# Transformer block: modulation, projections, attention with top-k, MLP

A Trainium2 kernel in raw Bass, and a series of changes to it. Each change is traced through the code, then its result is given.

The kernel runs one transformer block as a chain of stages: `modulation`, `projection`, `values`, `attention`, `output` and `mlp`. Each stage opens its own block, in which every engine has its own instruction stream, and `dram_tensor` buffers carry intermediate results between stages. In `projection`, the tensor engine accumulates each 128 by 512 unit in one of four `ps` banks from high and low parts of weights and activations; the scalar engine writes the scaled result to `ev_hi`, the vector engine writes the remainder to `ev_lo`, and the sync engine stores both from four rotating slots. The first two weight tiles are done group by group while the activations are prepared, and the other 24 are done in pairs by `Fori` loops, except that the gpsimd, scalar and vector engines do the last pair after theirs. Order between engines, and between dependent instructions of one engine, comes from explicit semaphores: compute instructions post 1 and DMAs post 16.

## The inputs

The reference program's inputs, by name, type and shape:

~~~text
x: float32 [1, 2048, 1024]
c: float32 [1, 1024]
norm1_g: float32 [1, 1024]
norm2_g: float32 [1, 1024]
w_ada: float32 [1, 1024, 6144]
b_ada: float32 [1, 6144]
w_in: float32 [1, 1024, 3280]
lam_q1: float32 [1, 64]
lam_k1: float32 [1, 64]
lam_q2: float32 [1, 64]
lam_k2: float32 [1, 64]
subln_g: float32 [1, 128]
w_out: float32 [1, 1024, 1024]
w_ff1: float32 [1, 1024, 4096]
w_ff2: float32 [1, 4096, 1024]
final_g: float32 [1024]
~~~

## The kernel

This version passes the check below. Parts that the changes do not touch are left out, as marked.

~~~python
import math
from contextlib import ExitStack
import concourse.bass as bass
from concourse import mybir
F32 = mybir.dt.float32
F32R = mybir.dt.float32r
I32 = mybir.dt.int32
U8 = mybir.dt.uint8
ALU = mybir.AluOpType
ACT = mybir.ActivationFunctionType
AX = mybir.AxisListType
P = 128
SEQ = 2048
DM = 1024
KT = DM // P
FF = 4 * DM
NB = SEQ // P
GT = 512
NG = SEQ // GT
DH = 64
A_HEADS, B_HEADS, I_HEADS = 4, 8, 16
N_IN = 3280
CT = (N_IN + P - 1) // P
LAST_COLS = N_IN - (CT - 1) * P
R_AQ, R_AK, R_AV, R_BQ, R_BK, R_BV, R_IQ, R_IK, R_IW = 0, 512, 1024, 1536, 2048, 2112, 2176, 3200, 3264
TOPK = min(256, SEQ // 4)
EPS = 1e-6
LAM_INIT = 0.8 - 0.6 * math.exp(0.0)
BIG = 1e30
SLOPE_A = [2.0 ** (-8.0 * (h + 1) / A_HEADS) for h in range(A_HEADS)]
SLOPE_B = [2.0 ** (-8.0 * (h + 1) / B_HEADS) for h in range(B_HEADS)]
IW_SCALE = (I_HEADS * DH) ** -0.5
TOPK_ROUNDS = 24
SHIFT_EXP = -12.0 * math.log(2.0)
def bc(ap, n=P):
    return ap.partition_broadcast(n)
class Scratch:
    def __init__(self, nc):
        def t(name, shape):
            return nc.dram_tensor("dram_" + name, shape, F32, kind="Internal").ap()
# ... lines 41 to 47 left out
class Keep:
    def __init__(self, nc, ctx):
        def sb(name, shape, dt=F32):
            return ctx.enter_context(nc.sbuf_tensor(name, shape, dt))
# ... lines 52 to 54 left out
def modulation(nc, keep, scr, c, norm1_g, norm2_g, w_ada, b_ada, lam_q1, lam_k1, lam_q2, lam_k2):
    EC = 6 * DM // GT
    w_view = w_ada[0].rearrange("(p k) e -> p k e", k=KT)
    with ExitStack() as ctx:
        def sb(name, shape, dt=F32):
            return ctx.enter_context(nc.sbuf_tensor(name, shape, dt))
        def sem(name):
            return ctx.enter_context(nc.semaphore(name))
        WB = 3
# ... lines 64 to 76 left out
        acc = ctx.enter_context(nc.psum_tensor("ada_psum", [P, 4, GT], F32))
        cps = ctx.enter_context(nc.psum_tensor("col_psum", [P, GT], F32))
# ... lines 79 to 91 left out
        s_keep = sem("s_keep")
        with nc.Block() as block:
            @block.sync
            def _(sp):
                sp.dma_start(ccol[:], c.rearrange("o (p k) -> p (o k)", k=KT)).then_inc(s_in, 16)
                for n, x in enumerate((lam_q1, lam_k1, lam_q2, lam_k2)):
                    sp.dma_start(lamt[:, n, :], bc(x[0])).then_inc(s_in, 16)
                for e in range(EC):
                    if e >= WB:
                        sp.wait_ge(s_mm, e - WB + 1)
                    sp.dma_start(w[:, e % WB], w_view[:, :, e * GT:(e + 1) * GT]).then_inc(s_w[e % WB], 16)
                    if e == 1:
                        sp.dma_start(bias[:], bc(b_ada[0])).then_inc(s_gain, 16)
                        sp.dma_start(gn[:, 0, :], bc(norm1_g[0])).then_inc(s_gain, 16)
                        sp.dma_start(gn[:, 1, :], bc(norm2_g[0])).then_inc(s_gain, 16)
                sp.wait_ge(s_mod, EC)
                sp.dma_start(scr.gates[0:1, :], mod[0:1, 2, :]).then_inc(s_gate, 16)
                sp.dma_start(scr.gates[1:2, :], mod[0:1, 5, :]).then_inc(s_gate, 16)
                sp.wait_ge(s_gate, 32)
            @block.gpsimd
            def _(pool):
                nc.gpsimd.memset(keep.ident[:], 0.0).then_inc(s_id, 1)
                pool.wait_ge(s_id, 1)
                nc.gpsimd.affine_select(out=keep.ident[:], in_=keep.ident[:], compare_op=ALU.not_equal,
                                        fill=1.0, base=0, pattern=[[-1, P]], channel_multiplier=1).then_inc(s_id, 1)
            @block.scalar
            def _(act):
                act.wait_ge(s_in, 16 * 5)
                nc.scalar.activation(ecol[:], ccol[:], ACT.Exp, scale=-1.0).then_inc(s_exp, 1)
                act.wait_ge(s_lam, 2)
                nc.scalar.activation(lams[:, 2:4], lams[:, 0:2], ACT.Exp).then_inc(s_exp, 1)
            @block.vector
            def _(dve):
                step = [0]
                def then(ins):
                    step[0] += 1
                    ins.then_inc(s_v, 1)
                    dve.wait_ge(s_v, step[0])
                nc.vector.memset(ones[:], 1.0)
                dve.wait_ge(s_exp, 1)
                then(nc.vector.tensor_scalar(ecol[:], ecol[:], 1.0, None, ALU.add))
                then(nc.vector.reciprocal(ecol[:], ecol[:]))
                then(nc.vector.tensor_tensor(cond[:], ccol[:], ecol[:], ALU.mult))
                for k in range(KT):
                    last = nc.vector.tensor_scalar(condb[:, k, :], ones[:], cond[:, k:k + 1], None, ALU.mult)
                last.then_inc(s_cond, 1)
                for n in range(2):
                    nc.vector.tensor_tensor_reduce(out=lamj[:], in0=lamt[:, 2 * n, :], in1=lamt[:, 2 * n + 1, :],
                                                   scale=1.0, scalar=0.0, op0=ALU.mult, op1=ALU.add,
                                                   accum_out=lams[:, n:n + 1]).then_inc(s_lam, 1)
                    dve.wait_ge(s_lam, n + 1)
                dve.wait_ge(s_exp, 2)
                nc.vector.scalar_tensor_tensor(out=keep.neg_lam[:], in0=lams[:, 3:4], scalar=-LAM_INIT,
                                               in1=lams[:, 2:3], op0=ALU.add, op1=ALU.subtract).then_inc(s_keep, 1)
                dve.wait_ge(s_gain, 16 * 3)
                for e in range(EC):
                    dve.wait_ge(s_mm, e + 1)
                    nc.vector.tensor_tensor(mod[:, e // 2, (e % 2) * GT:(e % 2 + 1) * GT], acc[:, e % 4, :],
                                            bias[:, e * GT:(e + 1) * GT], ALU.add).then_inc(s_mod, 1)
                dve.wait_ge(s_mod, EC)
                for n, m in enumerate((1, 4)):
                    nc.vector.scalar_tensor_tensor(out=rows[:, n, :], in0=mod[:, m, :], scalar=1.0, in1=gn[:, n, :],
                                                   op0=ALU.add, op1=ALU.mult).then_inc(s_rows, 1)
                dve.wait_ge(s_cps, 1)
                nc.vector.tensor_copy(keep.cols[:], cps[:, 0:4 * KT].rearrange("p (a k) -> p a k", a=4)).then_inc(s_keep, 1)
            @block.tensor
            def _(pe):
                pe.wait_ge(s_cond, 1)
                for e in range(EC):
                    pe.wait_ge(s_w[e % WB], 16 * (e // WB + 1))
                    if e >= 4:
                        pe.wait_ge(s_mod, e - 3)
                    for k in range(KT):
                        mm = nc.tensor.matmul(acc[:, e % 4, :], condb[:, k, :], w[:, e % WB, k, :],
                                              start=(k == 0), stop=(k == KT - 1))
                    mm.then_inc(s_mm, 1)
                pe.wait_ge(s_rows, 2)
                for a, row in enumerate((rows[0:1, 0, :], mod[0:1, 0, :], rows[0:1, 1, :], mod[0:1, 3, :])):
                    for k in range(KT):
                        mm = nc.tensor.matmul(cps[:, a * KT + k:a * KT + k + 1], row[:, k * P:(k + 1) * P],
                                              ones[0:1, 0:1], start=True, stop=True)
                mm.then_inc(s_cps, 1)
def projection(nc, keep, scr, x, w_in):
    w_view = w_in[0].rearrange("(k p) e -> p k e", p=P)
    x_view = x[0].rearrange("(g t p) d -> g p t d", p=P, t=GT // P)
    TG = GT // P
    EV = 4
    with ExitStack() as ctx:
        def sb(name, shape, dt=F32):
            return ctx.enter_context(nc.sbuf_tensor(name, shape, dt))
        def sem(name):
            return ctx.enter_context(nc.semaphore(name))
# ... lines 184 to 197 left out
        tps = ctx.enter_context(nc.psum_tensor("tps", [P, 4, GT], F32))
        ps = ctx.enter_context(nc.psum_tensor("ps", [P, 4, GT], F32))
# ... lines 200 to 218 left out
        s_v = sem("s_dve_step1")
        first = [(g, t) for g in range(NG) for t in range(2)]
        U = 2 * NG
        with nc.Block() as block:
            @block.gpsimd
            def _(pool):
                for t in range(2):
                    pool.dma_start(w_raw[:, t], w_view[:, :, t * P:(t + 1) * P]).then_inc(s_w[t], 16)
                with pool.Fori(1, CT // 2 - 1) as pair:
                    for t in range(2):
                        pool.wait_ge(s_whi, 2 * pair + t - 1)
                        pool.wait_ge(s_wlo, 2 * pair + t - 1)
                        pool.dma_start(w_raw[:, t], w_view[:, :, bass.ds(pair * (2 * P) + t * P, P)]).then_inc(s_w[t], 16)
                for t in range(2):
                    cols = P if t == 0 else LAST_COLS
                    tile = CT - 2 + t
                    pool.wait_ge(s_whi, tile - 1)
                    pool.wait_ge(s_wlo, tile - 1)
                    pool.dma_start(w_raw[:, t, :, 0:cols],
                                   w_view[:, :, tile * P:tile * P + cols]).then_inc(s_w[t], 16)
            def store(sp, n, row, col, done):
                sp.wait_ge(s_elo, done)
                for part, dst in ((ev_hi, scr.proj_hi), (ev_lo, scr.proj_lo)):
                    rows = bass.ds(row, P)
                    sp.dma_start(dst[rows, col:col + GT], part[:, n % EV, :].bitcast(F32)).then_inc(s_st[n % EV], 16)
            @block.sync
            def _(sp):
                for g in range(NG):
                    if g:
                        sp.wait_ge(s_tp, KT * g)
                    sp.dma_start(xt[:], x_view[g]).then_inc(s_x, 16)
                    for n in (2 * g, 2 * g + 1):
                        store(sp, n, first[n][1] * P, first[n][0] * GT, n + 1)
                with sp.Fori(1, CT // 2) as pair:
                    rows = [sp.snap(pair * (2 * P) + t * P) for t in range(2)]
                    done = [sp.snap(pair * U + n + 1) for n in range(U)]
                    for n in range(U):
                        store(sp, n, rows[n // NG], n % NG * GT, done[n])
                for n in range(EV):
                    sp.wait_ge(s_st[n], 32 * (CT * NG // EV))
            @block.scalar
            def _(act):
                def split_w(t, n):
                    act.wait_ge(s_w[t], 16 * n)
                    return nc.scalar.activation(w_hi[:, t], w_raw[:, t], ACT.Copy)
                def evac(n, tile, done, reuse):
                    act.wait_ge(s_mm, done)
                    if reuse is not None:
                        act.wait_ge(s_st[n % EV], reuse)
                    nc.scalar.activation(ev_hi[:, n % EV, :], ps[:, n % 4, :], ACT.Copy,
                                         scale=cur[:, tile:tile + 1]).then_inc(s_ehi, 1)
                for g in range(NG):
                    act.wait_ge(s_x, 16 * (g + 1))
                    for t in range(TG):
                        if g or t:
                            act.wait_ge(s_ss, g * TG + t)
                        nc.scalar.activation(junk[:], xt[:, t, :], ACT.Square,
                                             accum_out=ss[:, g * TG + t:g * TG + t + 1]).then_inc(s_ss, 1)
                    act.wait_ge(s_var, g + 1)
                    cols = slice(g * TG, (g + 1) * TG)
                    nc.scalar.activation(rstd[:, cols], rstd[:, cols], ACT.Sqrt).then_inc(s_std, 1)
                    if g == 0:
                        for t in range(2):
                            split_w(t, 1).then_inc(s_whi, 1)
                        act.wait_ge(s_cur, 2)
                    for k in range(KT):
                        act.wait_ge(s_u, g * KT + k + 1)
                        nc.scalar.activation(ht_hi[:, k, g * GT:(g + 1) * GT], u[:, k % 2, :], ACT.Copy).then_inc(s_hh, 1)
                    for n in (2 * g, 2 * g + 1):
                        evac(n, n % 2, n + 1, 32 * (n // EV) if n >= EV else None)
                def units(pair, last):
                    for n in range(U):
                        if n % NG == 0:
                            act.wait_ge(s_cur, pair * 2 + n // NG + 1)
                        evac(n, n // NG, pair * U + n + 1, pair * (U // EV * 32) + (n // EV) * 32)
                        if n == 0:
                            split_w(1, pair + 1).then_inc(s_whi, 1)
                        if n == NG and not last:
                            split_w(0, pair + 2).then_inc(s_whi, 1)
                split_w(0, 2).then_inc(s_whi, 1)
                with act.Fori(1, CT // 2 - 1) as pair:
                    units(pair, False)
                units(CT // 2 - 1, True)
            @block.vector
            def _(dve):
                def split_w(t, hi, done=None):
                    dve.wait_ge(s_whi, hi)
                    nc.vector.tensor_tensor(w_lo[:, t], w_raw[:, t], w_hi[:, t].bitcast(F32),
                                            ALU.subtract).then_inc(s_wlo, 1)
                    if done is not None:
                        dve.wait_ge(s_elo, done)
                    nc.vector.tensor_copy(cur[:, t:t + 1], scale[:, bass.ds(hi - 1, 1)]).then_inc(s_cur, 1)
                    dve.wait_ge(s_cur, hi)
                def evac(n, tile, done):
                    dve.wait_ge(s_ehi, done)
                    nc.vector.scalar_tensor_tensor(out=ev_lo[:, n % EV, :], in0=ps[:, n % 4, :],
                                                   scalar=cur[:, tile:tile + 1],
                                                   in1=ev_hi[:, n % EV, :].bitcast(F32),
                                                   op0=ALU.mult, op1=ALU.subtract).then_inc(s_elo, 1)
                nc.vector.memset(scale[:], 1.0).then_inc(s_v, 1)
                dve.wait_ge(s_v, 1)
                for h in range(A_HEADS):
                    nc.vector.memset(scale[:, R_AQ // P + h:R_AQ // P + h + 1], DH ** -0.5 / SLOPE_A[h])
                for h in range(B_HEADS):
                    t, r = R_BQ // P + h // 2, DH * (h % 2)
                    nc.vector.memset(scale[r:r + DH, t:t + 1], DH ** -0.5 / SLOPE_B[h])
                nc.vector.memset(scale[DH:P, CT - 1:CT], IW_SCALE).then_inc(s_sc, 1)
                dve.wait_ge(s_sc, 1)
                for g in range(NG):
                    cols = slice(g * TG, (g + 1) * TG)
                    dve.wait_ge(s_ss, (g + 1) * TG)
# ... lines 330 to 347 left out
                                                    keep.cols[:, 1, k:k + 1], ALU.mult, ALU.add).then_inc(s_u, 1)
                        if k:
                            dve.wait_ge(s_hh, n)
                            nc.vector.tensor_tensor(ht_lo[:, k - 1, g * GT:(g + 1) * GT], u[:, (k - 1) % 2, :],
                                                    ht_hi[:, k - 1, g * GT:(g + 1) * GT].bitcast(F32),
                                                    ALU.subtract).then_inc(s_hl, 1)
                    for n in (2 * g, 2 * g + 1):
                        evac(n, n % 2, n + 1)
                def units(pair, last):
                    for n in range(U):
                        evac(n, n // NG, pair * U + n + 1)
                        if n == 0:
                            split_w(1, pair * 2 + 2, pair * U + 1)
                        if n == NG and not last:
                            split_w(0, pair * 2 + 3, pair * U + NG + 1)
                split_w(0, 3, U)
                with dve.Fori(1, CT // 2 - 1) as pair:
                    units(pair, False)
                units(CT // 2 - 1, True)
            @block.tensor
            def _(pe):
                def unit(n, t, g):
                    i = 0
                    for k in range(KT):
                        for a, b in ((w_hi, ht_hi), (w_hi, ht_lo), (w_lo, ht_hi)):
                            mm = nc.tensor.matmul(ps[:, n % 4, :], a[:, t, k, :], b[:, k, g * GT:(g + 1) * GT],
                                                  start=(i == 0), stop=(i == 3 * KT - 1))
                            i += 1
                    mm.then_inc(s_mm, 1)
                for g in range(NG):
                    pe.wait_ge(s_xn, TG * (g + 1))
                    for k in range(KT):
                        n = g * KT + k
                        if n >= 4:
                            pe.wait_ge(s_u, n - 3)
                        for t in range(TG):
                            tr = nc.tensor.transpose(tps[:, k % 4, t * P:(t + 1) * P], xt[:, t, k * P:(k + 1) * P],
                                                     keep.ident[:])
                        tr.then_inc(s_tp, 1)
                    pe.wait_ge(s_hl, KT * (g + 1))
                    pe.wait_ge(s_wlo, 2)
                    for n in (2 * g, 2 * g + 1):
                        if n >= 4:
                            pe.wait_ge(s_elo, n - 3)
                        unit(n, first[n][1], g)
                with pe.Fori(1, CT // 2) as pair:
                    for n in range(U):
                        t, g = n // NG, n % NG
                        if g == 0:
                            pe.wait_ge(s_wlo, pair * 2 + t + 1)
                        pe.wait_ge(s_elo, pair * U + n - 3)
                        unit(n, t, g)
def values(nc, keep, scr, va, vb, iw):
    TG = GT // P
    with ExitStack() as ctx:
        def sb(name, shape, dt=F32):
            return ctx.enter_context(nc.sbuf_tensor(name, shape, dt))
        def sem(name):
            return ctx.enter_context(nc.semaphore(name))
# ... lines 407 to 409 left out
        ps = ctx.enter_context(nc.psum_tensor("v_psum", [P, 4, GT], F32))
        ps2 = ctx.enter_context(nc.psum_tensor("w_psum", [P, 4, GT], F32))
# ... lines 412 to 416 left out
        with nc.Block() as block:
            @block.sync
            def _(sp):
                for g in range(NG):
                    if g >= 2:
                        sp.wait_ge(s_mm, (g - 1) * TG)
                    for part, src in enumerate((scr.proj_hi, scr.proj_lo)):
                        tok = slice(g * GT, (g + 1) * GT)
                        sp.dma_start(av[:, g % 2, part].bitcast(F32),
                                     src[R_AV:R_AV + 512, tok].rearrange("(c p) t -> p c t", p=P)).then_inc(s_in[g % 2], 16)
                        sp.dma_start(bw[:, g % 2, part, 0].bitcast(F32), src[R_BV:R_BV + DH, tok]).then_inc(s_in[g % 2], 16)
                        sp.dma_start(bw[0:I_HEADS, g % 2, part, 1].bitcast(F32),
                                     src[R_IW:R_IW + I_HEADS, tok]).then_inc(s_in[g % 2], 16)
            @block.scalar
            def _(act):
                nc.scalar.activation(ident_r[:], keep.ident[:], ACT.Copy).then_inc(s_id, 1)
                for n in range(NB):
                    act.wait_ge(s_mm, n + 1)
                    nc.scalar.activation(va[:, n, :], ps[:, n % 4, :], ACT.Copy).then_inc(s_va, 1)
            @block.vector
            def _(dve):
                for n in range(NB):
                    dve.wait_ge(s_mm, n + 1)
                    nc.vector.tensor_copy(vb[:, n, :], ps2[:, n % 4, 0:DH]).then_inc(s_vb, 1)
                    nc.vector.tensor_copy(iw[:, n, :], ps2[:, n % 4, DH:DH + I_HEADS]).then_inc(s_vb, 1)
            @block.tensor
            def _(pe):
                pe.wait_ge(s_id, 1)
                for n in range(NB):
                    g, t = n // TG, n % TG
                    if t == 0:
                        pe.wait_ge(s_in[g % 2], 96 * (g // 2 + 1))
                    if n >= 4:
                        pe.wait_ge(s_va, n - 3)
                        pe.wait_ge(s_vb, 2 * (n - 3))
                    tok = slice(t * P, (t + 1) * P)
                    first = True
                    for c in range(4):
                        for part in range(2):
                            nc.tensor.matmul(ps[:, n % 4, c * P:(c + 1) * P], av[:, g % 2, part, c, tok], ident_r[:],
                                             start=first, stop=part == 1, skip_group_check=True)
                            first = False
                    first = True
                    for what, rows in ((0, DH), (1, I_HEADS)):
                        for part in range(2):
                            mm = nc.tensor.matmul(ps2[:, n % 4, what * DH:what * DH + rows],
                                                  bw[0:rows, g % 2, part, what, tok], ident_r[0:rows, 0:rows],
                                                  start=first, stop=part == 1, skip_group_check=True)
                            first = False
                    mm.then_inc(s_mm, 1)
def output(nc, keep, scr, x, subln_g, w_out):
    with ExitStack() as ctx:
        def sb(name, shape, dt=F32):
            return ctx.enter_context(nc.sbuf_tensor(name, shape, dt))
        def sem(name):
            return ctx.enter_context(nc.semaphore(name))
# ... lines 473 to 490 left out
        mps = ctx.enter_context(nc.psum_tensor("mps", [P, DM], F32))
        hps = ctx.enter_context(nc.psum_tensor("hps", [P, DM], F32))
        ops = ctx.enter_context(nc.psum_tensor("ops", [P, 2, DM], F32))
# ... lines 494 to 517 left out
        with nc.Block() as block:
            @block.sync
            def _(sp):
                sp.dma_start(g1[:], bc(scr.gates[0])).then_inc(s_c, 16)
                sp.dma_start(gcol[:, 0:1], subln_g[0].rearrange("(p o) -> p o", o=1)).then_inc(s_c, 16)
                for k in range(KT):
                    if k >= 2:
                        sp.wait_ge(s_wl, k - 1)
                    sp.dma_start(wo_raw[:, k % 2, :], w_out[0, k * P:(k + 1) * P, :]).then_inc(s_w[k % 2], 16)
                def load(slot, row):
                    sp.dma_start(mix[:, slot], scr.mix[bass.ds(row, P), :]).then_inc(s_in[slot], 16)
                    sp.dma_start(xin[:, slot], x[0, bass.ds(row, P), :]).then_inc(s_in[slot], 16)
                def store(slot, done, row):
                    sp.wait_ge(s_xn, done)
                    sp.dma_start(scr.x1[bass.ds(row, P), :], x1[:, slot]).then_inc(s_so[slot], 16)
                    sp.wait_ge(s_hl, done)
                    sp.dma_start(scr.h2_hi[bass.ds(row, P), :], h_hi[:, slot].rearrange("p k t -> p (k t)").bitcast(F32)).then_inc(s_so[slot], 16)
                    sp.dma_start(scr.h2_lo[bass.ds(row, P), :], h_lo[:, slot].rearrange("p k t -> p (k t)").bitcast(F32)).then_inc(s_so[slot], 16)
                for i in range(2):
                    load(i, i * P)
                with sp.Fori(0, NB // 2 - 1) as pair:
                    for slot in range(2):
                        row = sp.snap(pair * (2 * P) + slot * P)
                        ahead = sp.snap(pair * (2 * P) + (slot + 2) * P)
                        done = sp.snap(pair * 2 + slot + 1)
                        store(slot, done, row)
                        load(slot, ahead)
                for slot in range(2):
                    store(slot, NB - 1 + slot, (NB - 2 + slot) * P)
                for slot in range(2):
                    sp.wait_ge(s_so[slot], 48 * (NB // 2))
            @block.scalar
            def _(act):
                for k in range(KT):
                    act.wait_ge(s_w[k % 2], 16 * (k // 2 + 1))
                    nc.scalar.activation(wo_hi[:, k, :], wo_raw[:, k % 2, :], ACT.Copy).then_inc(s_wh, 1)
                def tile(i, slot, first):
                    act.wait_ge(s_q, i + 1)
                    nc.scalar.activation(st[:, 6:8, :], st[:, 4:6, :], ACT.Sqrt).then_inc(s_r, 1)
                    act.wait_ge(s_mu, i + 1)
                    if not first:
                        act.wait_ge(s_o, i)
                    nc.scalar.activation(mt_hi[:], ut[:, 0, :].rearrange("p (k t) -> p k t", k=KT), ACT.Copy).then_inc(s_mh, 1)
                    act.wait_ge(s_x1, i + 1)
                    nc.scalar.activation(junk[:], x1[:, slot], ACT.Square, accum_out=ss[:, 0:1]).then_inc(s_ss, 1)
                    act.wait_ge(s_var, i + 1)
                    nc.scalar.activation(ss[:, 2:3], ss[:, 1:2], ACT.Sqrt).then_inc(s_std, 1)
                    act.wait_ge(s_hu, i + 1)
                    store_free(act, i, slot)
                    nc.scalar.activation(h_hi[:, slot], ut[:, 1, :].rearrange("p (k t) -> p k t", k=KT), ACT.Copy).then_inc(s_hh, 1)
                def store_free(eng, i, slot):
                    if isinstance(i, int):
                        if i >= 2:
                            eng.wait_ge(s_so[slot], 48 * (i // 2))
                    else:
                        eng.wait_ge(s_so[slot], (i - slot) * 24)
                tile(0, 0, True)
                tile(1, 1, False)
                with act.Fori(1, NB // 2) as pair:
                    for slot in range(2):
                        tile(pair * 2 + slot, slot, False)
            @block.vector
            def _(dve):
# ... lines 581 to 587 left out
                STEPS = 16
                def tile(i, slot, first):
                    step[0] = 0
                    def then(ins):
                        step[0] += 1
                        ins.then_inc(s_v, 1)
                        dve.wait_ge(s_v, i * STEPS + step[0])
                    dve.wait_ge(s_in[slot], (i - slot) * 16 + 32)
                    heads = mix[:, slot, 0:512].rearrange("p (h d) -> p h d", h=4)
                    then(nc.vector.tensor_reduce(st[:, 0, :], heads, AX.X, ALU.max))
# ... lines 598 to 636 left out
                    if not first:
                        dve.wait_ge(s_ht, i)
                    nc.vector.tensor_scalar(xn[:], x1[:, slot], ss[:, 3:4], None, ALU.mult).then_inc(s_xn, 1)
                    dve.wait_ge(s_ht, i + 1)
                    if not first:
# ... lines 642 to 657 left out
            def _(pe):
                pe.wait_ge(s_wl, KT)
                def tile(i, slot, first):
                    pe.wait_ge(s_m, i + 1)
                    if not first:
# ... lines 663 to 689 left out
def mlp(nc, keep, scr, w_ff1, w_ff2, final_g, out):
    HALF = SEQ // 2
    HT = HALF // P
    FC = 2 * P
    NF = FC // P
    CH = FF // FC
    UN = NF * (HALF // GT)
    w1_view = w_ff1[0].rearrange("(k p) f -> p k f", p=P)
    with ExitStack() as ctx:
        def sb(name, shape, dt=F32):
            return ctx.enter_context(nc.sbuf_tensor(name, shape, dt))
        def sem(name):
            return ctx.enter_context(nc.semaphore(name))
# ... lines 703 to 720 left out
        p1 = ctx.enter_context(nc.psum_tensor("p1", [P, 4, GT], F32))
        p2 = ctx.enter_context(nc.psum_tensor("p2", [P, 2, DM], F32))
# ... lines 723 to 746 left out
        with nc.Block() as block:
            @block.sync
            def _(sp):
                def load_w1(n, at):
                    if not (isinstance(n, int) and n == 0):
                        sp.wait_ge(s_w1l, n)
                    sp.dma_start(w1_raw[:], w1_view[:, :, bass.ds(at, FC)]).then_inc(s_w1, 16)
                def load_w2(n, at):
                    if not (isinstance(n, int) and n == 0):
                        sp.wait_ge(s_w2l, n)
                    sp.dma_start(w2_raw[:], w_ff2[0, bass.ds(at, FC), :].rearrange("(f p) d -> p f d", p=P)).then_inc(s_w2, 16)
                for half in range(2):
                    if half:
                        sp.wait_ge(s_m1, CH * UN)
                        sp.wait_ge(s_o, 16 * HT)
                    for t in range(HT):
                        row = half * HALF + t * P
                        for dst, src in ((h_hi, scr.h2_hi), (h_lo, scr.h2_lo)):
                            sp.dma_start(dst[:, :, t * P:(t + 1) * P].bitcast(F32),
                                         src[row:row + P, :].rearrange("p (k t) -> p k t", k=KT)).then_inc(s_h, 16)
                        if t == 0:
                            load_w1(half * CH, 0)
                            load_w2(half * CH, 0)
                    with sp.Fori(1, CH) as c:
                        at = sp.snap(c * FC)
                        n = sp.snap(c + half * CH)
                        load_w1(n, at)
                        load_w2(n, at)
                    sp.wait_ge(s_w1l, (half + 1) * CH)
                    sp.wait_ge(s_w2l, (half + 1) * CH)
                    sp.dma_start(g2, bc(scr.gates[1])).then_inc(s_g, 16)
                    sp.dma_start(fg, bc(final_g)).then_inc(s_g, 16)
                    for t in range(HT):
                        n = half * HT + t
                        row = n * P
                        if t:
                            sp.wait_ge(s_x1_used, n)
                        sp.dma_start(x1, scr.x1[row:row + P, :]).then_inc(s_x, 16)
                        if t:
                            sp.wait_ge(s_fin, n)
                            sp.dma_start(out[0, row - P:row, :], total[:, t - 1, :]).then_inc(s_o, 16)
                    sp.wait_ge(s_fin, (half + 1) * HT)
                    sp.dma_start(out[0, row:row + P, :], total[:, HT - 1, :]).then_inc(s_o, 16)
                sp.wait_ge(s_o, 16 * NB)
            @block.scalar
            def _(act):
# ... lines 793 to 797 left out
                def split2(n):
                    act.wait_ge(s_w2, 16 * (n + 1))
                    if not (isinstance(n, int) and n == 0):
                        act.wait_ge(s_m2, n * HT)
                    nc.scalar.activation(w2_hi[:], w2_raw[:], ACT.Copy).then_inc(s_w2h, 1)
                def hidden(n, slot):
                    if not (isinstance(n, int) and n < 2):
                        act.wait_ge(s_m2, (n - 1) * HT)
                    for u in range(UN + 1):
                        if u < UN:
# ... lines 808 to 836 left out
            def _(dve):
# ... lines 838 to 842 left out
                def split1(n):
                    dve.wait_ge(s_w1h, n + 1)
                    nc.vector.tensor_tensor(w1_lo[:], w1_raw[:], w1_hi[:].bitcast(F32), ALU.subtract).then_inc(s_w1l, 1)
# ... lines 846 to 863 left out
                def add(n):
                    for t in range(HT):
                        dve.wait_ge(s_m2, n * HT + t + 1)
                        if isinstance(n, int) and n % CH == 0:
                            dve.wait_ge(s_z, n // CH + 1)
                        else:
                            dve.wait_ge(s_t, (n - 1) * HT + t + 1)
                        nc.vector.tensor_tensor(total[:, t, :], p2[:, t % 2, :], total[:, t, :], ALU.add).then_inc(s_t, 1)
                for half in range(2):
                    n0 = half * CH
                    if half:
                        dve.wait_ge(s_o, 16 * HT)
                    nc.vector.memset(total[:], 0.0).then_inc(s_z, 1)
                    split1(n0)
# ... lines 878 to 897 left out
                    add(n0 + CH - 1)
                    dve.wait_ge(s_g, 32 * (half + 1))
                    for t in range(HT):
                        m = half * HT + t
                        dve.wait_ge(s_t, half * CH * HT + (CH - 1) * HT + t + 1)
                        then(nc.vector.tensor_tensor(total[:, t, :], total[:, t, :], g2, ALU.mult))
                        dve.wait_ge(s_x, 16 * (m + 1))
# ... lines 905 to 912 left out
            def _(pe):
                def first(n):
                    pe.wait_ge(s_w1l, n + 1)
                    for u in range(UN):
                        if not (isinstance(n, int) and n == 0):
                            pe.wait_ge(s_sq, (n - 1) * UN + u + 1)
                        f, g = u // 2, u % 2
                        i = 0
                        for k in range(KT):
                            for a, b in ((w1_hi, h_hi), (w1_hi, h_lo), (w1_lo, h_hi)):
                                mm = nc.tensor.matmul(p1[:, u, :], a[:, k, f * P:(f + 1) * P], b[:, k, g * GT:(g + 1) * GT],
                                                      start=i == 0, stop=i == 3 * KT - 1)
                                i += 1
                        mm.then_inc(s_m1, 1)
                def second(n, slot):
                    pe.wait_ge(s_w2l, n + 1)
                    pe.wait_ge(s_al, n * UN + UN)
                    for t in range(HT):
                        if not (isinstance(n, int) and n == 0 and t < 2):
                            pe.wait_ge(s_t, n * HT + t - 1)
                        for d in range(DM // GT):
                            i = 0
                            for f in range(NF):
                                for a, b in ((a_hi, w2_hi), (a_hi, w2_lo), (a_lo, w2_hi)):
                                    mm = nc.tensor.matmul(p2[:, t % 2, d * GT:(d + 1) * GT],
                                                          a[:, slot, f, t * P:(t + 1) * P], b[:, f, d * GT:(d + 1) * GT],
                                                          start=i == 0, stop=i == 3 * NF - 1)
                                    i += 1
                        mm.then_inc(s_m2, 1)
                for half in range(2):
                    n0 = half * CH
                    pe.wait_ge(s_h, 32 * HT * (half + 1))
                    first(n0)
                    first(n0 + 1)
                    second(n0, 0)
                    with pe.Fori(0, (CH - 2) // 2) as pair:
                        for i in range(2):
                            first(pair * 2 + (n0 + i + 2))
                            second(pair * 2 + (n0 + i + 1), (i + 1) % 2)
                    second(n0 + CH - 1, 1)
SCH = 1024
ROUNDS_PER_GROUP = TOPK_ROUNDS // 6
class Job:
    def __init__(self, kind, **fields):
        self.kind = kind
        self.__dict__.update(fields)
# ... lines 959 to 969 left out
    def take(name):
        count[name] += 1
        return count[name] - 1
# ... lines 973 to 1075 left out
def attention(nc, keep, scr, va, vb, iw):
    plan = attention_plan()
    QU = 3
# ... lines 1079 to 1088 left out
    with ExitStack() as ctx:
        def sb(name, shape, dt=F32):
            return ctx.enter_context(nc.sbuf_tensor(name, shape, dt))
        def sem(name):
            return ctx.enter_context(nc.semaphore(name))
# ... lines 1094 to 1113 left out
        sps = ctx.enter_context(nc.psum_tensor("sps", [P, 2, SCH], F32))
        tps = ctx.enter_context(nc.psum_tensor("tps2", [P, 2, GT], F32))
        ops = ctx.enter_context(nc.psum_tensor("ops2", [P, 2, GT], F32))
# ... lines 1117 to 1132 left out
        TK_T, TK_N, TK_G, TK_R, TK_LO, TK_HI, TK_NEED = range(7)
        with nc.Block() as block:
            @block.sync
            def _(sp):
                def load_unit(n):
                    row, b, _ = units[n]
                    if n >= QU:
                        sp.wait_ge(s_qk, units[n - QU][2])
                    for dst, src in ((q_hi, scr.proj_hi), (q_lo, scr.proj_lo)):
                        view = src[row:row + 4 * DH, b * P:(b + 1) * P].rearrange("(m p) q -> p m q", p=DH)
                        for r in range(2):
                            sp.dma_start(dst[r * DH:(r + 1) * DH, n % QU].bitcast(F32), view).then_inc(s_q[n % QU], 16)
                load_unit(0)
                for hm in range(2 * A_HEADS):
                    for r, src in enumerate((scr.proj_hi, scr.proj_lo)):
                        sp.dma_start(ka[r * DH:(r + 1) * DH, hm].bitcast(F32),
                                     src[R_AK + hm * DH:R_AK + (hm + 1) * DH, :]).then_inc(s_k, 16)
                for dst, row in ((kb, R_BK), (ki, R_IK)):
                    for r, src in enumerate((scr.proj_hi, scr.proj_lo)):
                        sp.dma_start(dst[r * DH:(r + 1) * DH].bitcast(F32), src[row:row + DH, :]).then_inc(s_k, 16)
                for n in range(1, len(units)):
                    load_unit(n)
            @block.gpsimd
            def _(pool):
                nc.gpsimd.iota(second[:].bitcast(I32), pattern=[[1, SEQ]], base=P - SEQ - (P - 1),
                               channel_multiplier=0).then_inc(s_io, 1)
                nc.gpsimd.iota(probs[:, 0, 0:P].bitcast(I32), pattern=[[-1, P]], base=-(P - 1),
                               channel_multiplier=2).then_inc(s_io, 1)
                groups = [j.group for j in plan if j.kind == "out"]
                for g in groups:
                    if g.sparse:
                        pool.wait_ge(s_te, g.back + 1)
                        col, width = 512 + (g.g - 2) * 2 * DH, 2 * DH
                    else:
                        pool.wait_ge(s_oe, g.n + 1)
                        col, width = g.g * 2 * P, 2 * P
                    pool.dma_start(scr.mix[g.block * P:(g.block + 1) * P, col:col + width],
                                   mixst[:, g.n % 2, 0:width]).then_inc(s_mst[g.n % 2], 16)
                for n in range(2):
                    pool.wait_ge(s_mst[n], 16 * len(groups) // 2)
# ... lines 1173 to 1284 left out
            def _(dve):
# ... lines 1286 to 1290 left out
                def then(ins):
                    dve.wait_ge(s_v, mark(ins))
                def col(n):
                    return tk[:, n:n + 1]
# ... lines 1295 to 1303 left out
                for job in plan:
                    if job.kind in ("start", "round", "mask"):
                        length = P * (job.block + 1)
                    if job.kind == "score" and job.what == "index":
# ... lines 1308 to 1311 left out
                        if job.head == 0:
                            nc.vector.tensor_scalar(dst, got, w, None, ALU.mult).then_inc(s_sf, 1)
                        else:
                            dve.wait_ge(s_sf, job.n - job.chunks + 1)
# ... lines 1316 to 1401 left out
def hybrid_block(nc, x, c, norm1_g, norm2_g, w_ada, b_ada, w_in, lam_q1, lam_k1, lam_q2, lam_k2,
                 subln_g, w_out, w_ff1, w_ff2, final_g, out):
    scr = Scratch(nc)
    with ExitStack() as ctx:
# ... lines 1406 to 1408 left out
        with ExitStack() as inner:
            va = inner.enter_context(nc.sbuf_tensor("va", [P, NB, 512], F32))
            vb = inner.enter_context(nc.sbuf_tensor("vb", [P, NB, DH], F32))
            iw = inner.enter_context(nc.sbuf_tensor("iw", [P, NB, I_HEADS], F32))
# ... lines 1413 to 1416 left out
_INS = ["x", "c", "norm1_g", "norm2_g", "w_ada", "b_ada", "w_in", "lam_q1", "lam_k1", "lam_q2", "lam_k2",
        "subln_g", "w_out", "w_ff1", "w_ff2", "final_g"]
def kernel(**inputs):
# ... lines 1420 to 1424 left out
    for name in _INS:
        a = np.ascontiguousarray(inputs[name])
        arrays[f"in_{name}"] = a
        args.append(nc.dram_tensor(f"in_{name}", a.shape, mybir.dt.from_np(a.dtype), kind="ExternalInput").ap())
    args.append(nc.dram_tensor("out_0", (1, SEQ, DM), F32, kind="ExternalOutput").ap())
# ... lines 1430 to 1433 left out
~~~

## The check

Each version is built for the chip and then run in the instruction-level simulator with its race detector on. The run must end, and the outputs must be finite and agree with the reference within bounds. A version can fail by a data race (a PSUM bank conflict among them), a semaphore race, a deadlock, NaN or inf, wrong values, a read of memory that it has not written, or a refusal by the build. The simulator fills memory that was never written with NaN and refuses most reads of bytes that still belong to an earlier tile.

## Change 1, to the kernel above

~~~diff
--- before.py
+++ after.py
@@ -301,12 +301,10 @@
                 units(CT // 2 - 1, True)
             @block.vector
             def _(dve):
-                def split_w(t, hi, done=None):
+                def split_w(t, hi):
                     dve.wait_ge(s_whi, hi)
                     nc.vector.tensor_tensor(w_lo[:, t], w_raw[:, t], w_hi[:, t].bitcast(F32),
                                             ALU.subtract).then_inc(s_wlo, 1)
-                    if done is not None:
-                        dve.wait_ge(s_elo, done)
                     nc.vector.tensor_copy(cur[:, t:t + 1], scale[:, bass.ds(hi - 1, 1)]).then_inc(s_cur, 1)
                     dve.wait_ge(s_cur, hi)
                 def evac(n, tile, done):
@@ -357,10 +355,10 @@
                     for n in range(U):
                         evac(n, n // NG, pair * U + n + 1)
                         if n == 0:
-                            split_w(1, pair * 2 + 2, pair * U + 1)
+                            split_w(1, pair * 2 + 2)
                         if n == NG and not last:
-                            split_w(0, pair * 2 + 3, pair * U + NG + 1)
-                split_w(0, 3, U)
+                            split_w(0, pair * 2 + 3)
+                split_w(0, 3)
                 with dve.Fori(1, CT // 2 - 1) as pair:
                     units(pair, False)
                 units(CT // 2 - 1, True)
~~~

In `projection`, the vector engine's `split_w` no longer waits on `s_elo` before it copies the next `scale` column into `cur`. Two things are to be checked: whether every earlier `scalar_tensor_tensor` that reads `cur[:, t]` has read it before the copy overwrites it, and whether every scalar-engine `evac` that reads the old `cur[:, t]` is finished by then.

Before the loop, the last vector reader of column 0 is `evac(6, 0, 7)`: its `scalar_tensor_tensor` takes `scalar=cur[:, tile:tile + 1]` and posts count 7 of `s_elo`. `evac(7, 1, 8)` follows, then `split_w(0, 3)`, whose `tensor_copy` writes `cur[:, 0:1]`. Between that read and that write the vector engine waits only for `s_ehi` at 8 and `s_whi` at 3, both posted by the scalar engine. Behind them, the scalar engine's unit 7 needs `s_mm` at 8 and `s_st[3]` at 32, which is the store of unit 3; the tensor engine's unit 7 needs `s_hl` at 32 and `s_elo` at 4; `s_whi` at 3 also needs `s_w[0]` at 32, from a load that waits for `s_whi` and `s_wlo` at 1. Count 7 of `s_elo` appears nowhere in this chain, so no semaphore orders unit 6's read before the copy.

The scalar engine reads the old column 0 in its own `evac` of unit 6 and posts `s_ehi` to 7. The vector engine has waited for 7 and 8, so those readers are finished.

The conflict is between two vector instructions on `cur`. The Trainium skill's VectorE page reports that in its measurements one intervening op removed even a stale read after a write, and two stand here, so harm on a chip is unlikely; the race detector still requires the semaphore edge.

Verdict: it fails with a data race.

Result: the version failed with a data race.

~~~text
RaceCondition: Single-core race (core 0)
WRITE(cur_scale) without proper synchronization with prior op READ(cur_scale) which is DVE instruction #145, but this WRITE is only synchronized with DVE instructions through #144.
Prior Instruction I-978 : DVE TensorScalarPtr wait:S[s_evac_hi]>=7 out=[dt.float32r@ev_lo_set+1024:[[2048, 128], [1, 512]]] in=[dt.float32@ps_set+1024:[[2048, 128], [1, 512]], dt.float32@cur_scale_set:[[2, 128], [1, 1]], dt.float32@ev_hi_set+1024:[[2048, 128], [1, 512]]] op0=AluOpType.mult reverse0=False op1=AluOpType.subtract reverse1=False apply_transpose=False is_tensor_scalar_addr=False is_scalar_tensor_tensor=True is_tensor_tensor_scan=False negate_second_output=False  update:S[s_evac_lo]++1
[cut]
~~~

## Change 2, to the kernel above

~~~diff
--- before.py
+++ after.py
@@ -237,8 +237,8 @@
                     pool.dma_start(w_raw[:, t, :, 0:cols],
                                    w_view[:, :, tile * P:tile * P + cols]).then_inc(s_w[t], 16)
             def store(sp, n, row, col, done):
-                sp.wait_ge(s_elo, done)
-                for part, dst in ((ev_hi, scr.proj_hi), (ev_lo, scr.proj_lo)):
+                for part, dst, s in ((ev_hi, scr.proj_hi, s_ehi), (ev_lo, scr.proj_lo, s_elo)):
+                    sp.wait_ge(s, done)
                     rows = bass.ds(row, P)
                     sp.dma_start(dst[rows, col:col + GT], part[:, n % EV, :].bitcast(F32)).then_inc(s_st[n % EV], 16)
             @block.sync
@@ -250,10 +250,9 @@
                     for n in (2 * g, 2 * g + 1):
                         store(sp, n, first[n][1] * P, first[n][0] * GT, n + 1)
                 with sp.Fori(1, CT // 2) as pair:
-                    rows = [sp.snap(pair * (2 * P) + t * P) for t in range(2)]
-                    done = [sp.snap(pair * U + n + 1) for n in range(U)]
                     for n in range(U):
-                        store(sp, n, rows[n // NG], n % NG * GT, done[n])
+                        t, g = n // NG, n % NG
+                        store(sp, n, pair * (2 * P) + t * P, g * GT, pair * U + n + 1)
                 for n in range(EV):
                     sp.wait_ge(s_st[n], 32 * (CT * NG // EV))
             @block.scalar
~~~

In `projection`, `store` now waits on `s_ehi` before sending `ev_hi` and on `s_elo` before sending `ev_lo`, and the loop passes row and count as unsnapped expressions. Two things are to be checked: whether `ev_hi[:, n % EV]` is complete at `s_ehi >= done` and stays unchanged until its store has read it, and whether the unsnapped row addresses the same rows on every pass.

`ev_hi` is written only by the scalar engine's `evac`, which posts one `s_ehi` per unit: 8 units before the loop, then `U` = 8 per pair. Unit `pair * 8 + n` is therefore complete at `s_ehi >= pair * U + n + 1`, the `done` that `store` receives. The slot's next writer is the unit four later, and its `evac` first waits for `s_st[n % EV]` at `pair * 64 + (n // 4) * 32`. Each unit posts 32 there, 16 per store, so this count needs both stores of every earlier user of the slot. The new unit's own stores cannot fill it, since even the `ev_hi` store needs an `s_ehi` posted after that wait. Meanwhile the vector engine only reads `ev_hi`; `ev_lo` still waits for `s_elo`.

`pair` runs from 1 to 12 and only the loop's back edge changes it, after all eight units of the body are issued. Each store evaluates `pair * (2 * P) + t * P` with `t = n // NG`, the value formerly held in `rows[n // NG]`. Pair 12, `n` = 7 gives row 3200, column 1536 and count 104, which is `CT * NG`. Rows, columns and counts are unchanged on every pass.

Verdict: it passes the check.

Result: the version passed the check.

## Change 3, to the kernel above

~~~diff
--- before.py
+++ after.py
@@ -101,9 +101,9 @@
                         sp.wait_ge(s_mm, e - WB + 1)
                     sp.dma_start(w[:, e % WB], w_view[:, :, e * GT:(e + 1) * GT]).then_inc(s_w[e % WB], 16)
                     if e == 1:
-                        sp.dma_start(bias[:], bc(b_ada[0])).then_inc(s_gain, 16)
-                        sp.dma_start(gn[:, 0, :], bc(norm1_g[0])).then_inc(s_gain, 16)
-                        sp.dma_start(gn[:, 1, :], bc(norm2_g[0])).then_inc(s_gain, 16)
+                        sp.dma_start(bias[:], bc(b_ada[0])).then_inc(s_in, 16)
+                        sp.dma_start(gn[:, 0, :], bc(norm1_g[0])).then_inc(s_in, 16)
+                        sp.dma_start(gn[:, 1, :], bc(norm2_g[0])).then_inc(s_in, 16)
                 sp.wait_ge(s_mod, EC)
                 sp.dma_start(scr.gates[0:1, :], mod[0:1, 2, :]).then_inc(s_gate, 16)
                 sp.dma_start(scr.gates[1:2, :], mod[0:1, 5, :]).then_inc(s_gate, 16)
@@ -143,7 +143,7 @@
                 dve.wait_ge(s_exp, 2)
                 nc.vector.scalar_tensor_tensor(out=keep.neg_lam[:], in0=lams[:, 3:4], scalar=-LAM_INIT,
                                                in1=lams[:, 2:3], op0=ALU.add, op1=ALU.subtract).then_inc(s_keep, 1)
-                dve.wait_ge(s_gain, 16 * 3)
+                dve.wait_ge(s_in, 16 * 8)
                 for e in range(EC):
                     dve.wait_ge(s_mm, e + 1)
                     nc.vector.tensor_tensor(mod[:, e // 2, (e % 2) * GT:(e % 2 + 1) * GT], acc[:, e % 4, :],
~~~

In `modulation`, the loads of `bias` and `gn` now increment `s_in` instead of `s_gain`, and the vector engine waits for `s_in` at `16 * 8`. Two things are to be checked: whether the vector engine's wait covers all of `bias` and `gn`, and whether the scalar engine's wait for `s_in` at `16 * 5` can pass only once `ccol` and `lamt` have fully landed.

Eight DMAs now post to `s_in`: one for `ccol`, four for `lamt`, one for `bias` and two for `gn`, 16 each, 128 in all. The vector engine's `dve.wait_ge(s_in, 16 * 8)` asks for 128, which exists only when all eight have posted in full. It precedes the loop that reads `bias` and the later reads of `gn`, so that place holds.

The scalar engine waits for 80 on the same semaphore before its `Exp` reads `ccol`. The sync engine issues the five small loads, then the `w` loads for `e` = 0 and 1, and at `e == 1` the three moved loads. With `WB = 3` neither of those two steps waits, so all eight can be in flight before the scalar engine's wait passes. The Trainium skill's DMA page states that completion is not FIFO per issuing engine and that engines post their shares of the 16 separately.

The three `lamt` loads for `n` = 1 to 3 with `bias` and `gn[:, 0, :]` also make 5 * 16 = 80, with `ccol` and `lamt[:, 0, :]` still missing. The wait for `s_in` at `16 * 5` can then pass, and `Exp` reads a `ccol` that has not landed.

Verdict: it fails with a semaphore race.

Result: the version failed with a semaphore race.

~~~text
SemaphoreRace: Activation (I-95) waits for semaphore $100 s_small_in >= 80, which can be met by SP (I-52) (incremented it to 16), SP (I-53) (incremented it to 32), SP (I-54) (incremented it to 48), SP (I-55) (incremented it to 64), SP (I-56) (incremented it to 80) and also by SP (I-54) (incremented it to 48), SP (I-55) (incremented it to 64), SP (I-56) (incremented it to 80), SP (I-59) (incremented it to 96), SP (I-60) (incremented it to 112): on hardware the wait may pass after either.
~~~
